# A change to a kernel

A Trainium2 kernel in raw Bass. Each change is traced through the code before it is run; then its result is given, and at the end why.

## The inputs

From the reference program:

~~~python
D_MODEL = 1024
BATCH = 1
SEQ = 256
DEPTH = 2
BLOCK = 128
HEAD_DIM = 64
N_HEADS_FOX = 16
N_HEADS_DIL = 16
WIDTH_FOX = N_HEADS_FOX * HEAD_DIM
WIDTH_DIL = N_HEADS_DIL * HEAD_DIM
DIL_PATTERNS = ((128, 1), (512, 4), (2048, 16))
N_HEADS_RET = 4
RET_QK_DIM = 256
RET_V_DIM = 512
RET_CHUNK = 128
ROT_BASE = 10000.0
EPS = 1e-6
NEG = -1e30
N_EVEN = (DEPTH + 1) // 2
N_ODD = DEPTH // 2
EVEN_IN = 4 * WIDTH_FOX + N_HEADS_FOX + 4 * WIDTH_DIL
EVEN_MIX = WIDTH_FOX + WIDTH_DIL
ODD_IN = 2 * N_HEADS_RET * RET_QK_DIM + 2 * N_HEADS_RET * RET_V_DIM
ODD_MIX = N_HEADS_RET * RET_V_DIM
f32 = jnp.float32
N_HEADS = 8
N_KV = 2
HPG = N_HEADS // N_KV
ATTN_W = N_HEADS * HEAD_DIM
KV_W = N_KV * HEAD_DIM
CONV_CH = D_MODEL - ATTN_W
CONV_W = 3
D_MIX = ATTN_W + CONV_CH
CMP_BLOCK = 32
CMP_STRIDE = 16
CMP_HIDDEN = 256
SEL_BLOCK = 64
SEL_TOPN = 16
WINDOW = 512
WIN_QBLOCK = 128
SEL_QCHUNK = 64
D_FF = 2816
N_EXPERTS = 8
TOP_K = 2
D_FF_EXPERT = 1408
N_DENSE = (DEPTH + 1) // 2
def setup_inputs(seed=0):
    out = dict(first_inputs(seed))
    for name, value in second_inputs(seed + 1).items():
        if name != "x":
            out[name + "_2"] = value
    return out
def setup_inputs(seed=0):
    import zlib
    import numpy as np
    out = dict(_drawn_inputs(seed))
    spreads = {}
    factors = {'even_norm': 4.29, 'cmp_pos_2': 4.638, 'cmp_b1_2': 8.0, 'cmp_b2_2': 8.0, 'odd_norm': 8.0}
    for name, (base, spread) in spreads.items():
        noise = np.random.default_rng([zlib.crc32(name.encode()), seed]).standard_normal(out[name].shape)
        drawn = base * np.exp(spread * noise) if base else spread * noise
        out[name] = jnp.asarray(drawn.astype(out[name].dtype))
    for name, factor in factors.items():
        out[name] = (out[name] * factor).astype(out[name].dtype)
    return out
~~~

## The kernel

This version passes the check below. Parts that the changes do not touch are left out, as marked.

~~~python
from contextlib import ExitStack
import numpy as np
import concourse.bass as bass
from concourse import mybir
P = 128
S = 256
NT = S // P
D = 1024
KD = D // P
SLOT = 2048
RING, RING_BEFORE = 3, 4
HD = 64
AHEAD = 3
HF = 16
RH, RQK, RV = 4, 256, 512
NH, NKV = 8, 2
NCMP = 15
CB, CS = 32, 16
DEPTH = 2
FT = 22
# ... lines 21 to 24 left out
SCALE = HD ** -0.5
ALPHA = (2 * DEPTH) ** 0.25
EPS, LN_EPS = 1e-6, 1e-5
# ... lines 28 to 32 left out
EV_V, EV_G = (0, 20), (24, 28)
EV_OUT = 32
OD_V, OD_QK, OD_G, OD_OUT = 40, 48, 56, 64
L_IN = (72, 124)
I_KC, I_Q, I_KS, I_W1, I_U, I_C, I_B = 1, 2, 4, 5, 9, 11, 13
L_WO = (87, 139)
# ... lines 39 to 51 left out
PAIR_LOADS = [PAIR_PLACES.count(p) for p in range(PLACES)]
C_ID = 0
C_CAUSAL = C_ID + P
C_CMP = C_CAUSAL + 384
C_ROW = C_CMP + 2 * NCMP
# ... lines 57 to 63 stand in the diff
O_COS = O_RET + RH * 384
O_SIN = O_COS + S
N_EXTRA = O_SIN + S
E_ALL = E_CUM + NT * S
OUT_EVEN = [(0, 0), (1, 0), (0, 1), (1, 1), (2, 0), (3, 0), (2, 1), (3, 1)]
# ... lines 69 to 77 stand in the diff
V_B2V = V_B2K + 2
V_CONV = V_B2V + 128
N_VEC = V_CONV + 24
def shape_constants():
    c = np.zeros((P, N_CONST), np.float32)
# ... lines 83 to 90 left out
    count = sum(((dist >= 0) & (dist % r == 0) & (dist <= w)).astype(np.float64)
# ... lines 92 to 107 left out
    odd[:, O_COS:O_COS + S] = np.cos(ang.astype(np.float64))
    odd[:, O_SIN:O_SIN + S] = np.sin(ang.astype(np.float64))
    c[:, C_RANK:C_RANK + NE] = NE - np.arange(NE)
# ... lines 111 to 116 stand in the diff
        self.eng, self.sem, self.n = eng, sem, 0
    def __call__(self, ins):
        ins.then_inc(self.sem, 1)
        self.n += 1
    def sync(self):
        self.eng.wait_ge(self.sem, self.n)
def build(nc, a, out):
    ctx = ExitStack()
    with ctx:
        def sb(name, shape, dt=F32):
            return ctx.enter_context(nc.sbuf_tensor(name, shape, dt))
        def sem(name):
            return ctx.enter_context(nc.semaphore(name))
# ... lines 130 to 133 left out
        for group, j in ((w_hi, 2), (w_lo, 3)):
# ... lines 135 to 137 left out
        y_hi, y_lo = sb("y_hi", [P, FT, S], F32R), sb("y_lo", [P, FT, S], F32R)
        y_spare = [nc.alloc_sbuf_tensor_at(f"y_spare{j}", [P, FT, S], F32, offset=y_at + 4 * FT * S * j) for j in range(2)]
        x = sb("x", [P, NT, D])
        const = sb("const", [P, N_CONST])
        vec = sb("vec", [P, N_VEC])
# ... lines 143 to 147 left out
        prob = sb("prob", [P, 2 * AHEAD, 384])
        o_room = sb("o_room", [P, 512])
        probT = sb("probT", [P, 2, 384])
# ... lines 151 to 153 left out
        part = sb("part", [P, 2, 512])
        fox_rows = nc.alloc_sbuf_tensor_at("fox_rows", [P, S], F32R, offset=part_at)
        fox_pick = sb("fox_pick", [P, HF], F32R)
        extra = sb("extra", [P, N_EXTRA])
# ... lines 158 to 179 left out
        pcT = view(4032, (2, S))
        vcb = view(4544, (2, 2, P))
        cu = view(5568, (4, S))
        cz = view(6592, (4, S + 2))
        small_raw = arena[:, 6144:6144 + KD * NSMALL].rearrange("p (k a b) -> p k a b", k=KD, a=3)
        w2 = view(7624, (2, 2, 128))
        assert 7624 + 512 <= 8192
        xs = y_hi[:, 8:16, :].rearrange("p a b -> p (a b)")[:, 0:1920].rearrange("p (a b c) -> p a b c", b=2, c=NKV * NCMP)
# ... lines 188 to 194 stand in the diff
        g_ps = [ctx.enter_context(nc.psum_tensor(f"g_ps{j}", [P, 512], F32)) for j in range(3)]
        a_ps = [ctx.enter_context(nc.psum_tensor(f"a_ps{j}", [P, 512], F32)) for j in range(4)]
        o_ps = ctx.enter_context(nc.psum_tensor("o_ps", [P, 512], F32))
# ... lines 198 to 227 left out
        used = sem("used")
        g_free = [sem(f"g_free{j}") for j in range(3)]
# ... lines 230 to 233 left out
        small_hi_done, small_done = sem("small_hi_done"), sem("small_done")
        act_own, dve_own, pool_own = sem("act_own"), sem("dve_own"), sem("pool_own")
        root_in, root_done = sem("root_in"), sem("root_done")
        n_h, n_tr, n_hi, n_lo, o_full = sem("n_h"), sem("n_tr"), sem("n_hi"), sem("n_lo"), sem("o_full")
        ff_tr, ff_hi = sem("ff_tr"), sem("ff_hi")
        narrow_full = sem("narrow_full")
        f_in, f_exp, f_ln, f_log, f_cum, f_hi, f_c8 = (sem("f_" + n) for n in ("in", "exp", "ln", "log", "cum", "hi", "c8"))
        sc_full, mx_done, ex_done, p_done = (sem(n) for n in ("sc_full", "mx_done", "ex_done", "p_done"))
        tr_done, pv_done, o_free = (sem(n) for n in ("tr_done", "pv_done", "o_free"))
        pt_done = [sem("pt_even"), sem("pt_odd")]
        gate_done, y_made, y_split = sem("gate_done"), sem("y_made"), sem("y_split")
        y_last_hi = sem("y_last_hi")
        r_sc, r_dec, r_out, r_norm, r_tr, r_hi, r_lo = (
# ... lines 247 to 256 stand in the diff
        m_silu, m_hid = sem("m_silu"), sem("m_hid")
        m_tr, m_back, m_ytr, m_yhi, m_y, m_osb, m_sct, m_acc = (
            sem("m_" + n) for n in ("tr", "back", "ytr", "yhi", "y", "osb", "sct", "acc"))
        out_done = sem("out_done")
        g_slots = [s for a0, n in ([(0, 32), (40, 24), (91, 22)]
# ... lines 262 to 268 stand in the diff
        qkv = [(qT, kT, [v[:, t, :] for t in range(NT)]), (qT2, kT2, v2)]
        oT2 = view(4096, (KD, S))
        def gate_even(u):
            return arena[:, 512 * u:512 * u + 512]
        def pairs_even(b):
            q_, k_, v_ = qkv[b]
# ... lines 275 to 281 stand in the diff
        def pairs_sparse(l):
            jobs = []
            for p in range(NH // 2):
                g = p // 2
# ... lines 286 to 295 stand in the diff
        UNITS = FT // 2
        SCATTER_AFTER = {1: 0, 3: 1}
        TURN_SEL_AFTER = 5
# ... lines 299 to 305 left out
        def starts(order, nn):
            return min(n for n, o in enumerate(order) if o[1] == nn)
        def ends(order, nn):
# ... lines 309 to 316 stand in the diff
        @block.sync
        def _(sp):
            def load(s, to, turn=0):
                if LAST_THERE[to] is not None:
                    sp.wait_ge(lo_done, LAST_THERE[to] + 1 + turn)
                elif PLACE[to] >= PLACES_BEFORE:
                    sp.wait_ge(used, MOE - RING)
# ... lines 324 to 327 left out
            sp.dma_start(extra[:, G_AT:G_AT + D], a["gains"][0]).then_inc(gain_in, 16)
            sp.dma_start(const[:, 0:P], a["const"][:, 0:P]).then_inc(ident_in, 16)
# ... lines 330 to 430 left out
        def _(pe):
# ... lines 432 to 436 left out
            def mm32(ps, lhs, rhs, start=True, stop=True):
                return pe.matmul(ps, lhs, rhs, start=start, stop=stop, skip_group_check=True)
# ... lines 439 to 445 left out
            def rows_slot(s):
                pe.wait_ge(lo_done, s + 1)
                if g_nth[s] > 0:
                    pe.wait_ge(g_free[s % 3], g_nth[s])
                w = weights(s, (KD, S))
                for m in range(2):
                    for k in range(KD):
                        mm = parts_mm(g_ps[s % 3][:, m * S:(m + 1) * S],
                                      pick(w, lambda t: t[:, k, m * P:(m + 1) * P]),
                                      pick(from_x, lambda t: t[:, k, :]), k == 0, k == KD - 1)
                mm.then_inc(used, 1)
# ... lines 457 to 463 left out
            def token_slot(s):
                pe.wait_ge(lo_done, s + 1)
                if g_nth[s] > 0:
                    pe.wait_ge(g_free[s % 3], g_nth[s])
                token_mm(s, g_ps[s % 3], from_x, 0, True, True).then_inc(used, 1)
            def out_mm(s, order, n, t, rows_ready=None):
# ... lines 470 to 485 stand in the diff
                pe.wait_ge(lo_done, s + len(order))
                for t in range(NT):
                    for n in (n0, n0 + 1):
                        mm = out_mm(s, order, n, t, rows_ready if t == 0 and n == n0 else None)
                        if t == 1:
                            mm.then_inc(used, 1)
                        elif each or n > n0:
                            mm.then_inc(o_full, 1)
# ... lines 494 to 546 left out
            def begin(i, first, second=None):
# ... lines 548 to 560 left out
                first(1, every)
                if second:
                    second(1, every)
            def narrow_product(at, n):
# ... lines 565 to 571 stand in the diff
                        pe.wait_ge(mx_done, 2 * n)
                    if jb["k_ready"]:
                        pe.wait_ge(*jb["k_ready"])
                    if jb["mask"] == "cmp":
                        for t in range(NT):
                            for p in range(NH // 2):
                                at, g = (4 * t + p) * NCMP, p // 2
# ... lines 579 to 584 left out
                    for t, (at, keys) in enumerate(spans(jb)):
# ... lines 586 to 588 left out
                        if jb["fox"] is not None:
                            for h in range(2):
                                col = jb["fox"] + h
# ... lines 592 to 595 left out
                def turn(i, jb):
                    n = a0 + i
                    pe.wait_ge(p_done, n + 1)
                    for h in range(2):
                        if n >= 1:
                            pe.wait_ge(pt_done[h], n)
                        ps, pr = a_ps[2 + h], prob[:, 2 * (n % AHEAD) + h, :]
# ... lines 603 to 605 left out
                        else:
                            for c in range(3):
                                tr = turned(ps[:, c * P:(c + 1) * P], pr[:, c * P:(c + 1) * P])
                        tr.then_inc(tr_done, 1)
                def values(i, jb):
                    for h in range(2):
                        pe.wait_ge(pt_done[h], a0 + i + 1)
                    if jb["first"] and jb["group"] >= 1:
# ... lines 614 to 627 stand in the diff
                        scores(i, jobs[i])
                    if 2 <= i < len(jobs) + 2:
                        turn(i - 2, jobs[i - 2])
                    if i >= 3:
                        values(i - 3, jobs[i - 3])
                    between(i)
# ... lines 634 to 759 left out
            for l in range(DEPTH):
# ... lines 761 to 765 left out
                for s in (s0 + I_Q + 1, s0 + I_KS):
                    rows_slot(s)
                def compress(kind, h):
                    s, first = s0 + I_W1 + 2 * kind + h, s0 + I_W1
                    if kind == 0 and h == 0:
                        pe.wait_ge(xc_split, l + 1)
# ... lines 772 to 786 stand in the diff
                    pe.wait_ge(hid_done, l + 1)
                    for m in range(2):
                        mm32(g_ps[j][:, 0:30], w2[:, 0, m, :], hid[:, 0, m, :], m == 0, m == 1)
                    for g in range(NKV):
                        for m in range(2):
                            mm = mm32(g_ps[j][:, 128 + g * HD:128 + (g + 1) * HD],
# ... lines 793 to 818 stand in the diff
            on = [tiny[:, 16 + NE * t:16 + NE * (t + 1)] for t in range(NT)]
            pe.wait_ge(upto_in, 16)
            pe.wait_ge(m_on, 1)
            for t in range(NT):
                for u in range(t + 1):
                    mm32(a_ps[1][:, 16 * t:16 * t + NE], upto[:, u, t * P:(t + 1) * P], on[u], u == 0, u == t)
# ... lines 825 to 940 left out
        def _(act):
            own = Ticks(act, act_own)
            def split_hi(s, turn, slot):
# ... lines 944 to 949 left out
                act.activation(w_hi[w_place(s)][:, :], raw[PLACE[s]][:, :], ACT.Copy).then_inc(hi_done, 1)
            def ahead(s, turn=0):
                if s < MOE - RING_BEFORE:
                    split_hi(s + RING_BEFORE, turn, s + RING_BEFORE)
                elif s >= MOE - RING:
                    split_hi(s + RING, turn, s + RING + 33 * turn)
            def copy_slot(s, dst):
                act.wait_ge(used, s + 1)
                src = g_ps[s % 3][:, :].rearrange("p (a b) -> p a b", a=2)
                act.activation(dst, src, ACT.Copy).then_inc(g_free[s % 3], 1)
                ahead(s)
            def hi_x(i, t):
                for b in range(2):
# ... lines 963 to 969 stand in the diff
                            act.wait_ge(pc_ready, jobs[i]["k_ready"][1])
                            act.activation(pc_heads, pc_heads, ACT.Exp, scale=SCALE).then_inc(ex_done, 2)
                        return
                    n, slot = 2 * (a0 + i) + h, 2 * ((a0 + i) % AHEAD) + h
                    act.wait_ge(mx_done, n + 1)
                    for t, (at, keys) in enumerate(spans(jobs[i])):
                        pr = prob[:, slot, at:at + keys]
                        ins = act.activation(pr, pr, ACT.Exp, bias=stat[:, slot, t:t + 1], scale=-1.0,
                                             accum_out=stat[:, slot, 2 + t:3 + t])
                    ins.then_inc(ex_done, 1)
# ... lines 980 to 995 stand in the diff
                        copy_odd(i - 2)
                    if i < len(jobs):
                        exps(i, 1)
                    if i:
                        between(i - 1)
# ... lines 1001 to 1007 left out
            act.activation(small_hi, small_raw, ACT.Copy).then_inc(small_hi_done, 1)
            def even_slot(s):
                b, m = s // 12, s % 12
                act.wait_ge(used, s + 1)
                src = g_ps[s % 3][:, :].rearrange("p (a b) -> p a b", a=2)
                if s >= EV_G[0]:
                    ins = act.activation(gate_even(s - EV_G[0]), g_ps[s % 3][:, :], ACT.Silu)
                elif s - EV_V[b] in range(4):
                    for t in range(NT):
                        ins = act.activation(qkv[b][2][t][:, m % 4 * S:(m % 4 + 1) * S], src[:, t, :], ACT.Copy)
# ... lines 1018 to 1082 left out
            for l in range(DEPTH):
# ... lines 1084 to 1089 left out
                act.activation(xs[:, :, 0, :], xc_all, ACT.Copy).then_inc(xc_hi_done, 1)
                copy_slot(s0 + I_Q, sq[:, 0:2, :])
                act.wait_ge(rows_folded, l + 1)
                act.activation(gates[:, :, :], a_ps[1][:, 0:64].rearrange("p (a b) -> p a b", a=2)[:, :, 0:24],
                               ACT.Sigmoid).then_inc(gates_done, 1)
                copy_slot(s0 + I_Q + 1, sq[:, 2:4, :])
                s = s0 + I_KS
                act.wait_ge(used, s + 1)
                for g in range(NKV):
                    for d in range(2):
                        ins = act.activation(skd[64 * d:64 * d + 64, :, g, :],
# ... lines 1101 to 1129 stand in the diff
                        s = s0 + I_B + j
# ... lines 1131 to 1139 stand in the diff
                for t in range(NT):
                    hi_x(i, t)
                    ahead(L_WO[l] + 2 + t)
                    if l:
                        act.wait_ge(n_h, 4 * i + 2 * t + 2)
                        act.activation(t_hi[:, t, :], x[:, t, :], ACT.Copy).then_inc(m_thi, 1)
                def hidden(m):
                    s = FFN_IN + m
                    act.wait_ge(used, s + 1)
# ... lines 1149 to 1220 left out
        def _(dve):
# ... lines 1222 to 1230 left out
            def ahead(s, turn=0):
                if s < MOE - RING_BEFORE:
                    split_lo(s + RING_BEFORE, turn, s + RING_BEFORE)
                elif s >= MOE - RING:
                    split_lo(s + RING, turn, s + RING + 33 * turn)
            def chain(*steps):
                for step in steps:
                    own(step())
                    own.sync()
# ... lines 1240 to 1359 left out
            def router():
# ... lines 1361 to 1399 left out
                dve.tensor_scalar(loops[0:1, 0:1], most, float(PAIRS - 1), None, ALU.add).then_inc(m_loops, 1)
            def select(at, count):
                dve.tensor_copy(ranks_now[:, :, :, :], ranks[:, :, :, at]).then_inc(m_now, 1)
                dve.wait_ge(m_now, 1 + count)
                iota = const[:, C_IOTA:C_IOTA + P]
                for t in range(NT):
# ... lines 1406 to 1412 stand in the diff
                        src = a_ps[h][:, 0:8 * NCMP].rearrange("p (t q c) -> p t q c", t=2, q=4)
                        to = pc_heads.rearrange("p (t q h) c -> p t q h c", t=2, q=4)[:, :, :, h, :]
                        mask = const[:, C_CMP:C_CMP + 2 * NCMP].rearrange("p (t c) -> p t c", t=2)
                        dve.tensor_tensor(to, src, mask.unsqueeze(2).to_broadcast([P, 2, 4, NCMP]), ALU.add).then_inc(mx_done, 1)
                    dve.wait_ge(mx_done, 2 * (a0 + i + 1))
                    chain(lambda: dve.tensor_reduce(most, pc_heads, AX.X, ALU.max))
                    dve.tensor_tensor(pc_heads, pc_heads, most.unsqueeze(2).to_broadcast([P, 16, NCMP]),
                                      ALU.subtract).then_inc(pc_ready, 1)
# ... lines 1421 to 1428 left out
                def largest(i, jb):
# ... lines 1430 to 1434 left out
                    for h in range(2):
# ... lines 1436 to 1438 left out
                        for t, (at, keys) in enumerate(spans(jb)):
                            ins = dve.tensor_tensor_reduce(prob[:, slot, at:at + keys], a_ps[h][:, at:at + keys],
# ... lines 1441 to 1443 left out
                def inverse_sums(i, jb):
# ... lines 1445 to 1455 left out
                    for h in range(2):
                        for t, (at, keys) in enumerate(spans(jb)):
                            pr = prob[:, slots.start + h, at:at + keys]
                            ins = dve.tensor_scalar(pr, pr, stat[:, slots.start + h, 4 + t:5 + t], None, ALU.mult)
                    ins.then_inc(p_done, 1)
# ... lines 1461 to 1486 stand in the diff
            def part_free(u):
                if u >= 2:
                    dve.wait_ge(y_split, u - 1)
# ... lines 1490 to 1614 left out
            for l in range(DEPTH):
                s0 = L_IN[l]
                ahead(s0)
                def blocks(s):
                    ps = g_ps[s % 3][:, :].rearrange("p (a b) -> p a b", a=2)
                    dve.wait_ge(used, s + 1)
                    for g in range(NKV):
                        for par in range(2):
                            to = slice(64 * par, 64 * par + 64)
                            for half in range(2):
                                ks = slice(8 * half, 8 * half + 8)
                                src = ps[64 * g:64 * g + 64, :, :].rearrange(
                                    "p a (n r two) -> p a r n two", two=2, r=8)[:, :, :, half:half + NCMP, par]
                                pos = vec[to, V_POS + 32 * l:V_POS + 32 * l + 32].rearrange("p (a k) -> p a k", a=2)
                                ins = dve.tensor_tensor(xc[to, :, ks, g * NCMP:(g + 1) * NCMP], src,
                                                        pos[:, :, ks].unsqueeze(3).to_broadcast([64, 2, 8, NCMP]), ALU.add)
                            ins.then_inc(xc_made, 1)
                    dve.wait_ge(xc_made, 4 * (l + 1))
                    dve.tensor_scalar(tiny[:, 250:251], tiny[:, 192:193], 0.0, None, ALU.mult).then_inc(g_free[s % 3], 1)
# ... lines 1634 to 1636 left out
                dve.tensor_tensor(xs[:, :, 1, :], xc_all, xs[:, :, 0, :].bitcast(F32), ALU.subtract).then_inc(xc_split, 1)
                for m in range(I_Q, I_W1):
                    ahead(s0 + m)
                dve.wait_ge(gates_done, l + 1)
# ... lines 1641 to 1663 stand in the diff
                            src = cz[:, k + q, tap:tap + S]
                            if tap == 0:
                                own(dve.tensor_scalar(yp[:, q, :], src, w, None, ALU.mult))
# ... lines 1667 to 1683 stand in the diff
                        dve.wait_ge(kv_full, l + 1)
                        dve.tensor_scalar(kc2[:, :], g_ps[j][:, 0:30], vec[:, V_B2K + l:V_B2K + l + 1], None,
                                          ALU.add).then_inc(kc_done, 1)
                        for h in range(4):
                            rows = slice(32 * h, 32 * h + 32)
                            ins = dve.tensor_tensor(
                                vcb[rows, :, h // 2, HD * (h % 2):HD * (h % 2) + HD],
# ... lines 1691 to 1707 stand in the diff
                scaled_norm(i, L_WO[l] + 2, [(o_full, O_FULL[i] + 1), (o_full, O_FULL[i] + 2),
                                             (used, L_WO[l] + 3), (used, L_WO[l] + 4)])
                def hidden(m):
                    s = FFN_IN + m
                    j, yp = s % 3, part[:, m % 2, 0:S]
                    dve.wait_ge(gate_done, m + 1)
                    dve.wait_ge(y_split, Y_FFN + m - 1)
                    if m < 2:
                        dve.tensor_tensor(yp.rearrange("p (t c) -> p t c", t=2),
                                          gate_view(s)[:, 0:S].rearrange("p (t c) -> p t c", t=2),
                                          g_ps[j][:, :].rearrange("p (t g c) -> p t g c", t=2, g=2)[:, :, 1, :],
                                          ALU.mult).then_inc(g_free[j], 1)
# ... lines 1720 to 1830 left out
        two = gu[:, :, 2 * u:2 * u + 2].transpose(1, 0, 2, 3, 4)
        halves = [two[:, :, m] for m in range(2)] if u == 5 else [two[:, 4 * h:4 * h + 4] for h in range(2)]
        up += [h.reshape(1, P, SLOT) for h in halves]
    return np.concatenate(up + [wd.reshape(FT // 2, 2, P, D).transpose(0, 2, 1, 3).reshape(FT // 2, P, SLOT)])
def lay_out(i):
# ... lines 1836 to 1845 left out
    for l in range(DEPTH):
# ... lines 1847 to 1850 left out
        for kind in range(2):
# ... lines 1852 to 1856 left out
        else:
            for e in range(0, NE, 2):
                wg, wu = (np.concatenate([i[k][0, e], i[k][0, e + 1]], 1) for k in ("moe_wg_2", "moe_wu_2"))
                w.append(expert_slots(wg, wu, i["moe_wd_2"][0, e:e + 2].reshape(-1, D)))
    small.insert(1, i["moe_router_2"][0])
# ... lines 1862 to 1873 stand in the diff
        for kind in range(2):
            vec[:, V_POS + 32 * l + 16 * kind:V_POS + 32 * l + 16 * kind + 16] = tiles(i["cmp_pos_2"][l, kind])
            vec[:, V_B1 + 4 * l + 2 * kind:V_B1 + 4 * l + 2 * kind + 2] = tiles(i["cmp_b1_2"][l, kind])
            two = i["cmp_w2_2"][l, kind].reshape(2, P, HD).transpose(1, 0, 2)
            w2[l, :, kind, :, :HD] = two
            if kind == 0:
                w2[l, :, kind, :, HD:] = two
        vec[:, V_B2K + l] = np.tile(i["cmp_b2_2"][l, 0], 2)
# ... lines 1882 to 1884 left out
    const, extra = shape_constants()
# ... lines 1886 to 1903 left out
~~~

## The check

Each version is built for the chip and then run in the instruction-level simulator with its race detector on. The run must end, and the outputs must be finite and agree with the reference within bounds. A version can fail by a data race, a semaphore race, a deadlock, NaN or inf, wrong values, a read of memory that it has not written, or a refusal by the build. The simulator fills memory that was never written with NaN and refuses most reads of bytes that still belong to an earlier tile.

## Change 1, to the kernel above

~~~diff
--- before.py
+++ after.py
@@ -57,7 +57,8 @@
 C_RANK = C_ROW + 2
 C_IOTA = C_RANK + NE
 C_FOLD = C_IOTA + P
-N_CONST = C_FOLD + 3 * NH
+C_FOLD30 = C_FOLD + 24
+N_CONST = C_FOLD30 + 30
 E_DIL = 0
 E_CUM = E_DIL + 384
 O_RET = 0
@@ -69,9 +70,7 @@
 OUT_ODD = [(0, 0), (1, 0), (2, 0), (0, 1), (1, 1), (3, 0), (2, 1), (3, 1)]
 OUT_L = [(1, 0), (1, 1), (0, 0), (0, 1)]
 G_AT = 1024
-V_EVEN, V_ODD = 0, 8
-V_LN = 16
-V_BF = V_LN + 4 * 16
+V_BF = 0
 V_POS = V_BF + 16
 V_B1 = V_POS + 64
 V_B2K = V_B1 + 8
@@ -111,6 +110,7 @@
     c[:, C_IOTA:C_IOTA + P] = np.arange(P)
     for part in range(2):
         c[24 * part:24 * part + 24, C_FOLD:C_FOLD + 24] = np.eye(24)
+        c[30 * part:30 * part + 30, C_FOLD30:C_FOLD30 + 30] = np.eye(30)
     return c, np.stack([even, odd])
 class Ticks:
     def __init__(self, eng, sem):
@@ -188,7 +188,8 @@
         xc_all = arena[:, 2560:3520].rearrange("p (a b) -> p a b", b=NKV * NCMP)
         hid = extra[:, 0:120].rearrange("p (a b c) -> p a b c", a=2, b=2)
         kc2 = extra[:, 120:150]
-        hid_sum = extra[:, 152:272].rearrange("p (a b) -> p a b", a=4)
+        hid_rows = prob[0:60, 2:4, :].rearrange("p a b -> p (a b)")[:, 0:512]
+        soT = y_spare[1][:, 8:12, :]
         hid_v = extra[:, 512:1024].rearrange("p (m g h c) -> p m g h c", m=2, g=2, h=4)
         rows24 = prob[0:48, 0, 0:S]
         gates = extra[:, 288:336].rearrange("p (a b) -> p a b", a=NT)
@@ -247,10 +248,10 @@
             sem("r_" + n) for n in ("sc", "dec", "out", "norm", "tr", "hi", "lo"))
         r_y, r_ev, r_qk = sem("r_y"), sem("r_ev"), sem("r_qk")
         z_pad, xc_made, xc_hi_done, xc_split = sem("z_pad"), sem("xc_made"), sem("xc_hi_done"), sem("xc_split")
-        hid_added, hid_done, kv_full, kc_done, gates_done = (
-            sem(n) for n in ("hid_added", "hid_done", "kv_full", "kc_done", "gates_done"))
+        hid_copied, hid_turned, hid_done, kv_full, kc_done, gates_done = (
+            sem(n) for n in ("hid_copied", "hid_turned", "hid_done", "kv_full", "kc_done", "gates_done"))
         rows_copied, rows_folded, pc_ready = sem("rows_copied"), sem("rows_folded"), sem("pc_ready")
-        c_hi, c_lo, s_hi, s_lo = sem("c_hi"), sem("c_lo"), sem("s_hi"), sem("s_lo")
+        c_hi, c_lo, s_out, s_sum, s_hi, s_lo = (sem(n) for n in ("c_hi", "c_lo", "s_out", "s_sum", "s_hi", "s_lo"))
         m_d, m_exp, m_on, m_rank, upto_in, m_loops = (sem("m_" + n) for n in ("d", "exp", "on", "rank", "upto_in", "loops"))
         m_now, m_sel, m_x, m_xhi, m_xlo = (sem("m_" + n) for n in ("now", "sel", "x", "xhi", "xlo"))
         m_thi, m_tlo, m_ohi = (sem("m_" + n) for n in ("thi", "tlo", "ohi"))
@@ -262,7 +263,7 @@
                                    + [(L_IN[l] + c, n) for l in range(DEPTH) for c, n in ((0, 5), (I_W1 + 3, 1), (I_U, 6))])
                    for s in range(a0, a0 + n)]
         g_nth = {s: sum(1 for r in g_slots if r < s and r % 3 == s % 3) for s in g_slots}
-        A_L, CMP_JOB = (16, 25), 2
+        A_L = (16, 25)
         Y_FFN = 8
         qT2, kT2 = (u[:, 8:16, :] for u in y_spare)
         v2 = [u[:, 16:20, :].rearrange("p a b -> p (a b)") for u in y_spare]
@@ -275,7 +276,7 @@
             return [dict(q=[q_[b0:b0 + 64, p, :] for b0 in (0, 64)], k=[k_[b0:b0 + 64, p, :] for b0 in (0, 64)],
                          v=[[v_[t][:, HD * h:HD * h + HD] for t in range(NT)] for h in (2 * p, 2 * p + 1)],
                          mask="dil" if b else "causal", fox=None if b else 2 * p, gate=None, group=p,
-                         first=True, last=True, k_ready=None, v_ready=None, blocks=None) for p in range(HF // 2)]
+                         first=True, last=True, k_ready=None, v_ready=None) for p in range(HF // 2)]
         def kv_turn(l):
             s = L_IN[l] + I_W1 + 3
             return s % 3, g_nth[s]
@@ -286,10 +287,10 @@
                 for br in range(2):
                     k, vv = [skd[b:b + 64, br, g, :] for b in (0, 64)], [sv[:, t, br, g * HD:(g + 1) * HD] for t in range(NT)]
                     jobs.append(dict(q=[sq[b:b + 64, p, :] for b in (0, 64)], k=k, v=[vv, vv], mask="causal", fox=None,
-                                     gate=8 * (1 + br) + 2 * p, group=p, first=br == 0, last=br == 1 and p > 0,
-                                     k_ready=None, v_ready=None, blocks=p if br and p else None))
-            jobs.insert(CMP_JOB, dict(mask="cmp", group=0, first=False, last=True, k_ready=(kc_done, l + 1),
-                                      v_ready=(g_free[kv_turn(l)[0]], kv_turn(l)[1] + 1), blocks=0))
+                                     gate=8 * (1 + br) + 2 * p, group=p, first=br == 0, last=br == 1,
+                                     k_ready=None, v_ready=None))
+            jobs.append(dict(mask="cmp", group=NH // 2, first=True, last=False, k_ready=(kc_done, l + 1),
+                             v_ready=(g_free[kv_turn(l)[0]], kv_turn(l)[1] + 1)))
             return jobs
         def spans(jb):
             return ((0, P), (P, S))
@@ -309,8 +310,12 @@
             return max(n for n, o in enumerate(order) if o[1] == nn)
         ROWS_IN = {2: 32, 3: 80, 4: 96, 5: 144, 6: 160}
         O_FULL = {1: 0, 2: 1, 3: 2, 4: 4, 5: 7}
-        L_STEPS = {0: I_U, 1: I_U + 1, 2: I_C, 3: I_C + 1, 5: I_B, 7: I_B + 1}
-        STEP_KV, STEP_PARTS, STEP_OUT = 0, (6, 8), (9, 11)
+        L_STEPS = {0: (I_W1,), 1: (I_W1 + 1,), 2: (I_W1 + 2, I_W1 + 3), 3: (I_U,), 4: (I_U + 1,), 5: (I_C,), 6: (I_C + 1,),
+                   7: (I_B,), 8: (I_B + 1,)}
+        STEP_ROWS, STEP_GELU, STEP_KV, STEP_TAPS, STEP_PARTS, STEP_OUT = 2, 3, 4, (6, 7), (8, 9), (10, 11)
+        def last_bank(l):
+            s = L_IN[l] + I_C + 1
+            return s % 3, g_nth[s] + 1
         GATHER = (1, 3, 5, 7)
         block = ctx.enter_context(nc.Block())
         from_x, from_y = (x_hi, x_lo), (y_hi, y_lo)
@@ -470,16 +475,16 @@
                 kg, nn = order[n]
                 w = weights(s + n, (4, 512))
                 for k in range(4):
-                    if rows_ready and k == 3:
-                        pe.wait_ge(*rows_ready)
+                    if rows_ready and k % 2 == 0:
+                        pe.wait_ge(rows_ready[0], rows_ready[1] + k // 2)
                     mm = parts_mm(out_bank(t, nn)[:, :], pick(from_y, lambda u: u[:, 4 * kg + k, t * P:(t + 1) * P]),
                                   pick(w, lambda u: u[:, k, :]), k == 0 and n == starts(order, nn),
                                   k == 3 and n == ends(order, nn))
                 return mm
-            def out_slot(s, order, n):
+            def out_slot(s, order, n, rows_ready=None):
                 pe.wait_ge(lo_done, s + n + 1)
                 for t in range(NT):
-                    mm = out_mm(s, order, n, t)
+                    mm = out_mm(s, order, n, t, rows_ready if t == 0 else None)
                 mm.then_inc(used, 1)
             def out_pair(s, order, each, rows_ready=None):
                 n0 = len(order) - 2
@@ -565,7 +570,7 @@
                 part_of = narrow_part(None, at, n)
                 for t in range(NT):
                     part_of(t, range(KD))
-            def attention(jobs, a0, outs_read, between):
+            def attention(jobs, a0, outs_read, between, l_of=None):
                 def scores(i, jb):
                     n = a0 + i
                     if n >= 1:
@@ -614,14 +619,18 @@
                         pe.wait_ge(*outs_read(jb["group"] - 1))
                     if jb["v_ready"]:
                         pe.wait_ge(*jb["v_ready"])
-                    if jb["mask"] != "cmp":
-                        for t in range(NT):
-                            for h in range(2):
-                                mm = mm32(o_ps[64 * h:64 * h + 64, t * P:S], jb["v"][h][t], probT[:, h, t * S:S + t * P],
-                                          jb["first"] and t == 0, jb["last"] and t == 1 and jb["blocks"] is None)
-                    if jb["blocks"] is not None:
-                        g, j = divmod(jb["blocks"], 2)
-                        mm = mm32(o_ps[:, 0:S], vcb[:, g, j, :], pcT[:, g, :], False, True)
+                    if jb["mask"] == "cmp":
+                        bank, count = last_bank(l_of)
+                        pe.wait_ge(g_free[bank], count)
+                        for p in range(NH // 2):
+                            mm = mm32((o_ps, g_ps[bank])[p // 2][:, p % 2 * S:(p % 2 + 1) * S], vcb[:, p // 2, p % 2, :],
+                                      pcT[:, p // 2, :])
+                        mm.then_inc(pv_done, 1)
+                        return
+                    for t in range(NT):
+                        for h in range(2):
+                            mm = mm32(o_ps[64 * h:64 * h + 64, t * P:S], jb["v"][h][t], probT[:, h, t * S:S + t * P],
+                                      jb["first"] and t == 0, jb["last"] and t == 1)
                     mm.then_inc(pv_done, 1)
                 for i in range(len(jobs) + 3):
                     if i < len(jobs):
@@ -772,15 +781,19 @@
                         pe.wait_ge(g_free[first % 3], kv_turn(l)[1])
                     pe.wait_ge(lo_done, s + 1)
                     wh, wl = weights(s, (KD, S))
-                    for m in range(2):
-                        at = (2 * kind + m) * 64
-                        for k in range(KD):
-                            col, row = slice(m * P, (m + 1) * P), 16 * kind + KD * h + k
-                            pe.matmul(g_ps[first % 3][:, at:at + 60], wh[:, k, col], xs[:, row, :, :],
-                                      start=kind == 0 and h == 0 and m == 0 and k == 0, stop=False, skip_group_check=True)
-                            mm = pe.matmul(g_ps[first % 3][:, at:at + 30], wl[:, k, col], xs[:, row, 0, :],
-                                           start=False, stop=h == 1 and k == KD - 1, skip_group_check=True)
+                    for k in range(KD):
+                        out_, row = slice(kind * S, (kind + 1) * S), 16 * kind + KD * h + k
+                        pe.matmul(g_ps[first % 3][0:60, out_], xs[:, row, :, :].rearrange("p b c -> p (b c)"), wh[:, k, :],
+                                  start=kind == 0 and h == 0 and k == 0, stop=False, skip_group_check=True)
+                        mm = pe.matmul(g_ps[first % 3][0:30, out_], xs[:, row, 0, :], wl[:, k, :],
+                                       start=False, stop=h == 1 and k == KD - 1, skip_group_check=True)
                     mm.then_inc(used, 1)
+                def turn_rows():
+                    pe.wait_ge(hid_copied, l + 1)
+                    for c in range(4):
+                        mm = mm32(g_ps[(s0 + I_W1) % 3][:, c * 64:c * 64 + 30], hid_rows[:, c * P:(c + 1) * P],
+                                  const[0:60, C_FOLD30:C_FOLD30 + 30])
+                    mm.then_inc(hid_turned, 1)
                 def compressed():
                     j, _ = kv_turn(l)
                     pe.wait_ge(w2_in, 16 * (l + 1))
@@ -793,26 +806,27 @@
                                       hid_v[:, m, g, :, :].rearrange("p h c -> p (h c)"), w2[:, 1, m, 0:HD], m == 0, m == 1)
                     mm.then_inc(kv_full, 1)
                 def between(i):
-                    if i in L_STEPS:
-                        rows_slot(s0 + L_STEPS[i])
+                    for m in L_STEPS.get(i, ()):
+                        if m in range(I_W1, I_W1 + 4):
+                            compress((m - I_W1) // 2, (m - I_W1) % 2)
+                        else:
+                            rows_slot(s0 + m)
+                    if i == STEP_GELU:
+                        turn_rows()
                     if i == STEP_KV:
                         compressed()
                     if i == STEP_OUT[0]:
                         pe.wait_ge(mx_done, 2 * (A_L[l] + 9))
-                        pe.wait_ge(c_lo, 2 * (l + 1))
-                        out_slot(L_WO[l], OUT_L, 0)
+                        out_slot(L_WO[l], OUT_L, 0, (c_lo, 2 * l + 1))
                     if i == STEP_OUT[1]:
                         for h in range(2):
                             pe.wait_ge(pt_done[h], A_L[l] + 9)
                         out_slot(L_WO[l], OUT_L, 1)
-                for c in range(4):
-                    compress(c // 2, c % 2)
                 for s in (s0, s0 + I_Q, s0 + I_Q + 1, s0 + I_KS):
                     pe.wait_ge(g_free[s % 3], g_nth[s] + 1)
                 pe.wait_ge(gates_done, l + 1)
-                attention(pairs_sparse(l), A_L[l], lambda g: (s_lo, 4 * l + g + 1), between)
-                pe.wait_ge(s_lo, 4 * l + 3)
-                out_pair(L_WO[l], OUT_L, True, (s_lo, 4 * l + 4))
+                attention(pairs_sparse(l), A_L[l], lambda g: (s_out, 4 * l + g + 1), between, l)
+                out_pair(L_WO[l], OUT_L, True, (s_lo, 2 * l + 1))
                 if l == 0:
                     feed_forward(FFN_IN)
             begin(5, narrow_part(5, HF, NE))
@@ -963,7 +977,7 @@
                     act.wait_ge(n_tr, 4 * i + 2 * t + b + 1)
                     act.activation(x_hi[:, 4 * b:4 * b + 4, t * P:(t + 1) * P],
                                    out_bank(t, b)[:, :].rearrange("p (a b) -> p a b", a=4), ACT.Copy).then_inc(n_hi, 1)
-            def attention(jobs, a0, between, group_high=None):
+            def attention(jobs, a0, between, group_copy=None):
                 def exps(i, h):
                     if jobs[i]["mask"] == "cmp":
                         if h == 0:
@@ -980,16 +994,19 @@
                 def copy_odd(i):
                     m = a0 + i
                     act.wait_ge(tr_done, 2 * m + 2)
+                    halves = (0, 1) if group_copy else (1,)
                     if jobs[i]["mask"] == "cmp":
-                        act.activation(pcT[:, 1, :], a_ps[3][:, 0:S], ACT.Copy).then_inc(pt_done[1], 1)
+                        for h in halves:
+                            act.activation(pcT[:, h, :], a_ps[2 + h][:, 0:S], ACT.Copy).then_inc(pt_done[h], 1)
                         return
                     if m >= 1:
                         act.wait_ge(pv_done, m)
-                    act.activation(probT[:, 1, :], a_ps[3][:, 0:384], ACT.Copy).then_inc(pt_done[1], 1)
+                    for h in halves:
+                        act.activation(probT[:, h, :], a_ps[2 + h][:, 0:384], ACT.Copy).then_inc(pt_done[h], 1)
                 for i in range(len(jobs) + 4):
-                    if group_high and i >= 4 and jobs[i - 4]["last"]:
+                    if group_copy and i >= 4 and jobs[i - 4]["last"]:
                         act.wait_ge(pv_done, a0 + i - 3)
-                        group_high(jobs[i - 4]["group"])
+                        group_copy(jobs[i - 4]["group"])
                     if i < len(jobs):
                         exps(i, 0)
                     if 2 <= i < len(jobs) + 2:
@@ -1101,29 +1118,34 @@
                                              g_ps[s % 3][64 * g:64 * g + 64, :].rearrange("p (a b) -> p a b", a=2),
                                              ACT.Copy)
                 ins.then_inc(g_free[s % 3], 1)
-                for m in range(I_KS, I_W1 + 3):
-                    ahead(s0 + m)
-                act.wait_ge(hid_added, l + 1)
-                act.wait_ge(z_pad, 2 + l)
-                for kind in range(2):
-                    for m in range(2):
-                        b1 = V_B1 + 4 * l + 2 * kind + m
-                        src = hid_sum[:, 2 * kind + m, :]
-                        if kind == 0:
-                            act.activation(hid[:, 0, m, :], src, ACT.Gelu_apprx_tanh, bias=vec[:, b1:b1 + 1])
-                        else:
-                            src = src.rearrange("p (g c) -> p g c", g=2)
-                            for g in range(NKV):
-                                ins = act.activation(hid_v[:, m, g, :, 0:NCMP],
-                                                     src[:, g, :].unsqueeze(1).to_broadcast([P, 4, NCMP]),
-                                                     ACT.Gelu_apprx_tanh, bias=vec[:, b1:b1 + 1])
-                ins.then_inc(hid_done, 1)
-                ahead(s0 + I_W1 + 3)
+                ahead(s)
+                def gelus():
+                    act.wait_ge(hid_turned, l + 1)
+                    act.wait_ge(z_pad, 2 + l)
+                    for kind in range(2):
+                        for m in range(2):
+                            b1 = V_B1 + 4 * l + 2 * kind + m
+                            c = 2 * kind + m
+                            src = g_ps[(s0 + I_W1) % 3][:, c * 64:c * 64 + 30]
+                            if kind == 0:
+                                act.activation(hid[:, 0, m, :], src, ACT.Gelu_apprx_tanh, bias=vec[:, b1:b1 + 1])
+                            else:
+                                src = src.rearrange("p (g c) -> p g c", g=2)
+                                for g in range(NKV):
+                                    ins = act.activation(hid_v[:, m, g, :, 0:NCMP],
+                                                         src[:, g, :].unsqueeze(1).to_broadcast([P, 4, NCMP]),
+                                                         ACT.Gelu_apprx_tanh, bias=vec[:, b1:b1 + 1])
+                    ins.then_inc(hid_done, 1)
                 def between(i):
-                    m = L_STEPS.get(i)
-                    if m in (I_U, I_U + 1):
-                        copy_slot(s0 + m, cu[:, 2 * (m - I_U):2 * (m - I_U) + 2, :])
-                    elif m is not None:
+                    if i == STEP_GELU:
+                        gelus()
+                    for m in L_STEPS.get(i, ()):
+                        if m in (I_U, I_U + 1):
+                            copy_slot(s0 + m, cu[:, 2 * (m - I_U):2 * (m - I_U) + 2, :])
+                            continue
+                        if m == I_W1 + 3:
+                            act.wait_ge(used, s0 + m + 1)
+                            act.activation(hid_rows, g_ps[(s0 + I_W1) % 3][0:60, :], ACT.Copy).then_inc(hid_copied, 1)
                         ahead(s0 + m)
                     if i in STEP_PARTS:
                         j = STEP_PARTS.index(i)
@@ -1131,9 +1153,12 @@
                         act.wait_ge(g_free[s % 3], g_nth[s] + 1)
                         act.activation(y_hi[:, 4 + 2 * j:6 + 2 * j, :], part[:, j, :].rearrange("p (a b) -> p a b", a=2),
                                        ACT.Copy).then_inc(c_hi, 1)
-                def group_high(g):
-                    act.activation(y_hi[:, g, :], o_ps[:, 0:S], ACT.Copy).then_inc(s_hi, 1)
-                attention(pairs_sparse(l), A_L[l], between, group_high)
+                def group_copy(g):
+                    act.activation(soT[:, g, :], o_ps[:, 0:S], ACT.Copy).then_inc(s_out, 1)
+                attention(pairs_sparse(l), A_L[l], between, group_copy)
+                for j in range(2):
+                    act.wait_ge(s_sum, 2 * l + j + 1)
+                    act.activation(y_hi[:, 2 * j:2 * j + 2, :], soT[:, 2 * j:2 * j + 2, :], ACT.Copy).then_inc(s_hi, 1)
                 i = 3 + 2 * l
                 for s in range(L_WO[l], L_WO[l] + 2):
                     ahead(s)
@@ -1406,7 +1431,7 @@
                     for e in range(2):
                         r = ranks_now[:, 0, t, e:e + 1]
                         dve.tensor_scalar(sel[:, t, e, :], iota, r, None, ALU.is_equal).then_inc(m_sel, 1)
-            def attention(jobs, a0, group_out, between, late_outputs=False):
+            def attention(jobs, a0, group_out, between):
                 most, total = tiny[:, 0:16], tiny[:, 16:32]
                 def largest_blocks(i, jb):
                     for h in range(2):
@@ -1461,26 +1486,18 @@
                 def copy_even(i, jb):
                     m = a0 + i
                     dve.wait_ge(tr_done, 2 * m + 1)
-                    if jb["mask"] == "cmp":
-                        dve.tensor_copy(pcT[:, 0, :], a_ps[2][:, 0:S]).then_inc(pt_done[0], 1)
-                        return
                     if m >= 1:
                         dve.wait_ge(pv_done, m)
                     dve.tensor_copy(probT[:, 0, :], a_ps[2][:, 0:384]).then_inc(pt_done[0], 1)
-                def group_of(i):
-                    if i >= 4 and jobs[i - 4]["last"]:
+                for i in range(len(jobs) + 4):
+                    if group_out and i >= 4 and jobs[i - 4]["last"]:
                         dve.wait_ge(pv_done, a0 + i - 3)
                         group_out(jobs[i - 4]["group"])
-                for i in range(len(jobs) + 4):
-                    if not late_outputs:
-                        group_of(i)
                     if i < len(jobs):
                         largest(i, jobs[i])
                     if 1 <= i <= len(jobs):
                         inverse_sums(i - 1, jobs[i - 1])
-                    if late_outputs:
-                        group_of(i)
-                    if 2 <= i < len(jobs) + 2:
+                    if group_out and 2 <= i < len(jobs) + 2:
                         copy_even(i - 2, jobs[i - 2])
                     if i:
                         between(i - 1)
@@ -1641,23 +1658,14 @@
                 for t in range(NT):
                     own(dve.tensor_scalar(gates[:, t, 0:NH], gates[:, t, 0:NH], const[:, C_ROW + t:C_ROW + t + 1],
                                           None, ALU.mult))
-                for m in range(I_W1, I_W1 + 3):
-                    ahead(s0 + m)
-                j = (s0 + I_W1) % 3
-                dve.wait_ge(used, s0 + I_W1 + 4)
-                ps = g_ps[j][:, 0:256].rearrange("p (a b) -> p a b", a=4)
-                chain(lambda: dve.tensor_copy(hid_sum, ps[:, :, 30:60]))
-                dve.tensor_tensor(hid_sum, ps[:, :, 0:30], hid_sum, ALU.add).then_inc(hid_added, 1)
-                ahead(s0 + I_W1 + 3)
                 def gated_input(s, ps, k):
                     dve.wait_ge(used, s + 1)
                     u = s0 + I_U + k // 2
                     dve.wait_ge(g_free[u % 3], g_nth[u] + 1)
                     dve.tensor_tensor(cz[:, k:k + 2, 2:2 + S], ps, cu[:, k:k + 2, :], ALU.mult).then_inc(g_free[s % 3], 1)
                     dve.wait_ge(g_free[s % 3], g_nth[s] + 1)
-                def convolved(s, ps, k):
+                def taps(k):
                     yp = part[:, k // 2, :].rearrange("p (a b) -> p a b", a=2)
-                    dve.wait_ge(z_pad, 2 + l)
                     for tap in range(3):
                         for q in range(2):
                             w = vec[:, V_CONV + 12 * l + 4 * tap + k + q:V_CONV + 12 * l + 4 * tap + k + q + 1]
@@ -1667,17 +1675,18 @@
                             else:
                                 own(dve.scalar_tensor_tensor(yp[:, q, :], src, w, yp[:, q, :], ALU.mult, ALU.add))
                         own.sync()
+                def gated_taps(s, ps, k):
+                    yp = part[:, k // 2, :].rearrange("p (a b) -> p a b", a=2)
                     dve.wait_ge(used, s + 1)
                     dve.tensor_tensor(yp, yp, ps, ALU.mult).then_inc(g_free[s % 3], 1)
                 def between(i):
-                    m = L_STEPS.get(i)
-                    if m is not None:
+                    for m in L_STEPS.get(i, ()):
                         s = s0 + m
                         ps = g_ps[s % 3][:, :].rearrange("p (a b) -> p a b", a=2)
                         if m in (I_C, I_C + 1):
                             gated_input(s, ps, 2 * (m - I_C))
                         elif m in (I_B, I_B + 1):
-                            convolved(s, ps, 2 * (m - I_B))
+                            gated_taps(s, ps, 2 * (m - I_B))
                         ahead(s)
                     if i == STEP_KV:
                         j, _ = kv_turn(l)
@@ -1691,17 +1700,26 @@
                                 g_ps[j][rows, 128:256].rearrange("p (a b) -> p a b", a=2),
                                 vec[rows, V_B2V + 64 * l:V_B2V + 64 * (l + 1)].unsqueeze(1).to_broadcast([32, 2, HD]), ALU.add)
                         ins.then_inc(g_free[j], 1)
+                    if i in STEP_TAPS:
+                        taps(2 * STEP_TAPS.index(i))
                     if i in STEP_PARTS:
                         j = STEP_PARTS.index(i)
                         dve.wait_ge(c_hi, 2 * l + j + 1)
                         dve.tensor_tensor(y_lo[:, 4 + 2 * j:6 + 2 * j, :], part[:, j, :].rearrange("p (a b) -> p a b", a=2),
                                           y_hi[:, 4 + 2 * j:6 + 2 * j, :].bitcast(F32), ALU.subtract).then_inc(c_lo, 1)
-                def outputs(g):
-                    dve.wait_ge(s_hi, 4 * l + g + 1)
-                    dve.tensor_tensor(y_lo[:, g, :], o_ps[:, 0:S], y_hi[:, g, :].bitcast(F32), ALU.subtract).then_inc(s_lo, 1)
                 own.sync()
                 dve.wait_ge(z_pad, 2 + l)
-                attention(pairs_sparse(l), A_L[l], outputs, between, True)
+                attention(pairs_sparse(l), A_L[l], None, between)
+                dve.wait_ge(pv_done, A_L[l] + 9)
+                dve.wait_ge(s_out, 4 * l + 4)
+                banks = o_ps, g_ps[last_bank(l)[0]]
+                for j in range(2):
+                    two = soT[:, 2 * j:2 * j + 2, :]
+                    dve.tensor_tensor(two, banks[j][:, :].rearrange("p (a b) -> p a b", a=2), two, ALU.add).then_inc(s_sum, 1)
+                for j in range(2):
+                    dve.wait_ge(s_hi, 2 * l + j + 1)
+                    dve.tensor_tensor(y_lo[:, 2 * j:2 * j + 2, :], soT[:, 2 * j:2 * j + 2, :],
+                                      y_hi[:, 2 * j:2 * j + 2, :].bitcast(F32), ALU.subtract).then_inc(s_lo, 1)
                 i = 3 + 2 * l
                 for n in range(2):
                     ahead(L_WO[l] + n)
@@ -1862,12 +1880,8 @@
     vec = np.zeros((P, N_VEC), np.float32)
     def tiles(a):
         return a.reshape(-1, P).T
-    vec[:, V_EVEN:V_EVEN + 8], vec[:, V_ODD:V_ODD + 8] = tiles(i["even_norm"][0]), tiles(i["odd_norm"][0])
     norms = [("ln_in", None), ("ln1", 0), ("ln2", 0), ("ln1", 1), ("ln2", 1)]
     pick = [[i[f"{n}_{c}_2"] if l is None else i[f"{n}_{c}_2"][l] for c in "gb"] for n, l in norms]
-    for j in range(4):
-        for c in range(2):
-            vec[:, V_LN + 16 * j + 8 * c:V_LN + 16 * j + 8 * c + 8] = tiles(pick[j][c])
     vec[:, V_BF:V_BF + HF] = i["even_b_f"][0][None]
     w2 = np.zeros((DEPTH, P, 2, 2, P), np.float32)
     for l in range(DEPTH):
~~~

### Trace

1. Hunks in order.
- Constants: `C_FOLD30` gains 30 columns, `V_EVEN/V_ODD/V_LN` go, and a 30-wide identity is stacked twice in rows 0-59.
- Views: `hid_sum` goes. `hid_rows = prob[0:60, 2:4, :]` (512 columns) and `soT = y_spare[1][:, 8:12, :]` come.
- Semaphores: `hid_copied`, `hid_turned`, `s_out`, `s_sum` come and `hid_added` goes.
- Jobs: `blocks` goes, and the cmp job moves to the end with group 4.
- Steps: `L_STEPS` takes the W1 slots at 0-2, and `STEP_*` and `last_bank` are set.
- PE: `out_mm` waits in two stages; cmp values go to `o_ps` and a `g_ps` bank; `compress` is transposed; `turn_rows` is added; `s_out` replaces `s_lo` for `o_ps`.
- ACT: it copies both halves; `gelus`, the `hid_rows` copy, `group_copy` and the final high parts are added.
- DVE: `group_out=None`, `taps` is split from `gated_taps`, and the final sum and low parts are added.
- Host: the unused norm vectors go.

2. Transposed compress. The hi matmul writes `g_ps[first % 3][0:60, out_]` from a stationary operand of 60 columns, and the lo one writes rows 0:30. `start` is true only at kind 0, h 0, k 0, and clears the bank's bits on quadrants 0 and 1. Kind 1 uses columns 256:512, whose bits are clear, so its first hi product overwrites; the lo product follows it on the same columns and adds. One row holds 512 fp32, exactly a bank. The Trainium skill's zero-region rule in "PSUM — Partial Sum Buffer" supports this.

3. `turn_rows`: lhsT is `hid_rows[:, c*P:(c+1)*P]` (60 x 128), rhs is 60 x 30, and the output is 128 x 30 at columns 64c. The stacked identity adds hi rows 0-29 to rows 30-59, which hold x_lo times w_hi. All four use start=True as single-matmul groups, so nothing is lost by clearing bits. The old bank contents were read by the ACT copy before `hid_copied`. Closed by `pe.wait_ge(hid_copied, l + 1)`.

4. Banks, l=0, s0=72. W1 starts at 77, bank 2; 80 is also bank 2. U slots 81, 82 use banks 0, 1. C slots 83, 84 use banks 2, 0. B slots 85, 86 use banks 1, 2. Slot 83 at step 5 needs bank 2 freed by the KV step at 4. `last_bank` is 84 % 3 = 0, freed by `gated_input` at DVE `between(6)`, and no B slot returns to it. For l=1, s0=124: the first is bank 0, C+1 = 136 is bank 1, and B slots take 2 and 0. No conflict there.

5. Who else uses `prob` slots 2 and 3 while `hid_rows` lives? Slot arithmetic is `2 * ((a0 + i) % AHEAD) + h` with AHEAD 3. For a0=16: job 0 is 16%3=1, slots 2,3; job 1 is slots 4,5; job 2 is slots 0,1; job 3 is 19%3=1, slots 2,3. For a0=25, 25%3=1 gives the same assignment.

6. When is `hid_rows` written? The copy stands in ACT `between(2)` under `m == I_W1 + 3`. The ACT loop calls `exps(i, 0)`, `copy_odd(i - 2)`, `exps(i, 1)`, then `between(i - 1)`. So iteration 3 runs `exps(3, 0)`, `copy_odd(1)`, `exps(3, 1)`, and only then `between(2)`. Job 3's exponentials already lie in slots 2 and 3, and the copy replaces them on partitions 0-59: all 384 columns of slot 2 and columns 0-127 of slot 3.

7. Could job 3 already be finished with those bytes? No. DVE scales them in `inverse_sums(3)` in its iteration 4, and PE transposes them in `turn(3)` at iteration 5. Nothing rewrites the exponentials between. Job 0, the earlier user, had been transposed at PE iteration 2, so only job 3 suffers.

8. Is it a race instead? PE `between(3)` waits `hid_copied`, then runs `turn_rows`, and only then issues `scores(4)`. DVE iteration 4 runs `largest(4)`, which consumes those scores, before `inverse_sums(3)`. Its wait is in lines left out, but `sc_full` exists for it. The chain copy, `hid_copied`, `turn_rows`, `scores(4)`, `largest(4)`, `inverse_sums(3)` orders both the clobbering write and the PE read before the multiply. On the ACT side, the exps and the copy are on one strict FIFO queue, and DVE's writes for job 3 precede via `mx_done`. The overwrite is therefore ordered, and the hidden sums themselves reach `turn_rows` intact.

9. Effect: job 3 is p=1, br=1. Its rows 0-59 of head 0 in both query tiles, and of head 1 for the first tile, become pre-activations times the gate over the softmax sum, with masked keys nonzero as well. They are finite but unrelated to probabilities. `values(3)` adds them into `o_ps` for group 1, and from there they pass through `soT` into `y_hi` and the output projection. Both layers are hit.

10. Deadlock check. ACT iteration 3 waits `used` for slot s0+8, which PE issues in `between(2)` before `scores(3)`. `gelus` (ACT iteration 4) waits on `turn_rows`, PE `between(3)`; `compressed` waits on `hid_done` at PE `between(4)`, while ACT needs only scores(4), turn(2) and values(1), all earlier. `c_lo` comes from DVE iterations 9 and 10, and PE waits at `between(10)`. No cycle.

11. Output path. The cmp job's values wait `outs_read(3)`, which is `s_out` 4l+4, so `o_ps` is free. DVE waits `pv_done` A_L+9 and `s_out`, sums in place, and gives `s_sum`; ACT then gives `s_hi`, and DVE gives `s_lo`. `soT` is `y_lo` rows 8:12, clear of rows 0:8 written here. The old q/k batch there is finished. PE waits `s_lo` 2l+1 at k=0 and 2l+2 at k=2, matching the pairs of rows. `taps` is covered by `dve.wait_ge(z_pad, 2 + l)` before the attention.

12. Weighing: the only fault found is the overwrite of job 3's exponentials. It holds on every schedule, because the ACT instructions stand in that program order, and its neighbours are ordered by semaphores. The forecast is finite wrong values; a race report on the same bytes is the lesser possibility.

Verdict before the run: it gives wrong values (chance of passing: 5 in 100).

### Result

The version failed with a data race.

~~~text
RaceCondition: Single-core race (core 0)
WRITE(prob) without proper synchronization with prior op WRITE(prob) which is Activation instruction #270, but this WRITE is only synchronized with Activation instructions through #269.
Prior Instruction I-10353 : ACT Activation wait:S[mx_done]>=39 out=[dt.float32@prob_set+768:[[2304, 128], [1, 128]], dt.float32@stat_set+14:[[36, 128], [1, 1]]] in=[dt.float32@prob_set+768:[[2304, 128], [1, 128]], dt.float32@stat_set+12:[[36, 128], [1, 1]], -1, 0] func=ActivationFunctionType.Exp 
Current Instruction I-10366 : ACT Activation wait:S[used]>=81 out=[dt.float32@prob_set+768:[[2304, 60], [1, 512]]] in=[dt.float32@g_ps2_set:[[512, 60], [1, 512]], 0, 1, 0] func=ActivationFunctionType.Copy  update:S[hid_copied]++1
~~~

## Trying a fix

Step 6 found this overwrite. I-10353, waiting `mx_done` 39, is job 3's first exponential in slot 2 (`prob_set+768`); I-10366 is the `hid_rows` copy with no wait covering it. The copy needs slots 4 and 5, whose job 1 readers `copy_odd(1)` has awaited.

~~~diff
--- before.py
+++ after.py
@@ -189,5 +189,5 @@
         hid = extra[:, 0:120].rearrange("p (a b c) -> p a b c", a=2, b=2)
         kc2 = extra[:, 120:150]
-        hid_rows = prob[0:60, 2:4, :].rearrange("p a b -> p (a b)")[:, 0:512]
+        hid_rows = prob[0:60, 4:6, :].rearrange("p a b -> p (a b)")[:, 0:512]
         soT = y_spare[1][:, 8:12, :]
         hid_v = extra[:, 512:1024].rearrange("p (m g h c) -> p m g h c", m=2, g=2, h=4)
~~~

Job 1's exponentials pass through `ex_done`, `p_done` and `tr_done` before the copy, so slots 4 and 5 are free. Job 4 reuses them only after `scores(4)`, which follows `turn_rows` on PE. Both layers start at slot 2, so the choice holds twice. The remaining risk is a second fault that this race hid, in the late compressed job or the final sums, or an alias in left-out lines; a pass is likelier. Chance of passing: 82 in 100.

The patched version passed the check.

The pass confirms that slots 4 and 5 are free from the copy to `turn_rows`, in both layers; the patched version was not run on a chip. The patch cures the fault, adds no wait and gives up nothing of the change. That job 4 writes those slots only after `scores(4)` rests on DVE's wait in left-out lines. The view now depends on the copy's step, since the slots rotate.

## Why change 1 failed

A scratch view may lie over a rotating buffer only while its slots are idle: earlier accesses known complete before the write, and the next user held back until the last read. The message shows that the race detector asks this of two writes on one engine too. Before the change the hidden sums lay in `extra[:, 152:272]`, outside `prob`, and were read before the attention, so they shared no slot of `prob`.

A wait on job 3's exponentials alone, which was not tried, would have ordered these two writes and kept the clobber. On a chip too, even with the writes in program order, the copy destroys exponentials that `inverse_sums` and `turn` still need.

The trace in hindsight. Steps 5 to 7 found the right bytes, the right job and the right order of calls. Step 8 went wrong: "the exps and the copy are on one strict FIFO queue", so "The overwrite is therefore ordered". It took queue order for completion. The Trainium skill's VectorE page reports stale same-engine reads without a semaphore, a ScalarE accumulator output used as the next `scale` among them, so FIFO issue proves no completed write.

The code showed the gap: `exps` attaches `ins.then_inc(ex_done, 1)` to the last span only, and the copy's own wait is only `act.wait_ge(used, s0 + m + 1)`. `used` comes from PE's `between(2)`, issued before `scores(3)`, so it cannot cover job 3's exponentials. The chain in step 8 starts at the copy and orders only what follows it.

Step 12 then ranked wrong values above the race on the same bytes, and its "It holds on every schedule" rests on the same program order, which does not satisfy this race detector. The wrong values of step 9 follow from the code if the copy lands last, but were never reached in the run. Moving the view alone made the patched version pass, so no second fault was hidden from this check.

To carry over. When a scratch view is laid over a rotating buffer, list the slots live at the write. For each earlier access to those bytes, on the same engine too, find the wait or explicit drain that shows it complete, and find what holds the next user back until the last read. Between two ACT writes to the same bytes, queue order alone does not satisfy this race detector.
